# A change to a kernel

A Trainium2 kernel in Tile for eight cores. Each change is traced through the code before it is run; then its result is given, and at the end why.

## The inputs

From the reference program:

~~~python
D_MODEL = 1024
BATCH = 1
SEQ = 128
DEPTH = 2
DEC_BATCH = 1
DEC_SEQ = 512
PAST_LEN = 128
GRID_W = 64
EPS = 1e-6
H_A = 8
DK = 64
DV = 64
W_A = H_A * DV
QKV_W = 2 * H_A * DK + H_A * DV
CONV_K = 3
CHUNK = 64
W_B = 512
HY_ORDER = 2
HY_EMB = 33
HY_HID = 64
HY_DECAY_TARGET = 1e-2
HY_FAST_PCT = 0.3
HY_SLOW_PCT = 1.5
G_C = 8
DC = 64
W_C = G_C * DC
N_BRANCH = 3
D_FF = ((8 * D_MODEL + 3 * 256 - 1) // (3 * 256)) * 256
OFF_Z = QKV_W
OFF_B = OFF_Z + W_A
OFF_A = OFF_B + 2 * H_A
OFF_HY = OFF_A + 2 * H_A
OFF_FN = OFF_HY + (HY_ORDER + 1) * W_B
OFF_GATE = OFF_FN + W_C
D_IN = OFF_GATE + N_BRANCH * D_MODEL
kernel_name = "hybrid_deltanet_hyena_fnet_diffusion_step"
~~~

The reference program's inputs, by name, type and shape, before any split over the cores:

~~~text
x_prompt: bfloat16 [1, 128, 1024]
x_sample: bfloat16 [1, 512, 1024]
state_delta: bfloat16 [1, 2, 2, 8, 64, 64]
c: bfloat16 [1, 1024]
c_ctx: bfloat16 [1024]
w_mod: bfloat16 [2, 1024, 6144]
b_mod: bfloat16 [2, 6144]
norm1_g: bfloat16 [2, 1024]
norm2_g: bfloat16 [2, 1024]
w_in: bfloat16 [2, 1024, 7200]
conv_qkv: bfloat16 [2, 3, 1536]
a_log: bfloat16 [2, 2, 8]
dt_bias: bfloat16 [2, 2, 8]
norm_a: bfloat16 [2, 64]
conv_hy: bfloat16 [2, 3, 1536]
hy_w1: bfloat16 [2, 33, 64]
hy_b1: bfloat16 [2, 64]
hy_freq: bfloat16 [2, 64]
hy_w2: bfloat16 [2, 64, 64]
hy_b2: bfloat16 [2, 64]
hy_w3: bfloat16 [2, 64, 2048]
hy_bias: bfloat16 [2, 2, 512]
w_pa: bfloat16 [2, 512, 1024]
w_pb: bfloat16 [2, 512, 1024]
w_pc: bfloat16 [2, 512, 1024]
w_o: bfloat16 [2, 1024, 1024]
w_gu: bfloat16 [2, 1024, 5632]
w_down: bfloat16 [2, 2816, 1024]
norm_f: bfloat16 [1024]
~~~

## The kernel

This version passes the check below. Parts that the changes do not touch are left out, as marked.

~~~python
import math
import numpy as np
import ml_dtypes
import concourse.bass as bass
from concourse import mybir
F32 = mybir.dt.float32
BF = mybir.dt.bfloat16
AF = mybir.ActivationFunctionType
ALU = mybir.AluOpType
AX = mybir.AxisListType
ALL = [list(range(8))]
EPS = 1e-6
def input_shard_spec():
    c8 = ("core_a", "core_b", "hbm")
    return {
        "x_prompt": (None, c8, None),
        "x_sample": (None, c8, None),
        "w_mod": (None, c8, None),
        "c": (None, c8),
        "c_ctx": (c8,),
        "state_delta": (None, None, None, c8, None, None),
        "a_log": (None, None, c8),
        "dt_bias": (None, None, c8),
        "hy_bias": (None, None, c8),
    }
def _bf(a):
    return np.ascontiguousarray(np.asarray(a, np.float64).astype(np.float32)).astype(ml_dtypes.bfloat16)
def _f32(a):
    return np.ascontiguousarray(np.asarray(a, np.float64).astype(np.float32))
def _constants():
    c = {}
    i = np.arange(128)[:, None]
    j = np.arange(128)[None, :]
    NEG = -30000.0
# ... lines 35 to 55 left out
    def hy(L):
        n = 2 * L
        t = np.arange(L)
        w = np.pi * (2 * np.arange(L) + 1) / n
        ang = np.outer(t, w)
        fw = np.stack([np.cos(ang), np.sin(ang)], 0)
        iv = np.stack([np.cos(ang.T), np.sin(ang.T)], 0) * (2.0 / n)
        return fw, iv
    def fn(L):
        t = np.arange(L)
        ang = 2 * np.pi * (np.outer(t, t) % L) / L
        s = 1.0 / math.sqrt(64 * L)
        return np.stack([np.cos(ang) * s, -np.sin(ang) * s], 0)
    def pt(m, L):
        return m.reshape(2, L // 128, 128, L).transpose(2, 0, 1, 3).reshape(128, -1)
# ... lines 71 to 76 left out
    def zpos(L):
        t = np.linspace(0, 1, L)[:, None]
        wp = (2 * np.pi / L) * np.arange(L)[:, None]
        fr = np.linspace(1e-4, 15, 16)[None, :]
        return np.concatenate([t, np.cos(fr * wp), -np.sin(fr * wp)], 1)
# ... lines 82 to 84 left out
    dl = np.abs(np.linspace(math.log(1e-2) / 1.5, math.log(1e-2) / 0.3, 512))
    win = np.concatenate([np.exp(-np.linspace(0, 1, 512)[:, None] * dl), np.exp(-np.linspace(0, 1, 128)[:, None] * dl)], 0)
    win = win.reshape(5, 128, 8, 64).transpose(2, 1, 0, 3)
    c["win"] = _bf(win.reshape(8 * 128, 320))
    quarter = 256
    om = 1.0 / (10000.0 ** (np.arange(quarter) / quarter))
    tk = np.arange(512)
    def emb(pos):
        a = pos[:, None] * om[None]
        return np.concatenate([np.sin(a), np.cos(a)], 1)
# ... lines 95 to 102 left out
def kernel(tc, ins, outs):
    nc = tc.nc
    V, S, G, T, SP = nc.vector, nc.scalar, nc.gpsimd, nc.tensor, nc.sync
    C = {k: nc.inline_tensor(v, name="const_" + k) for k, v in _constants().items()}
    pid = SP.partition_id()
    with tc.sbuf_pool(name="cst", bufs=1) as cst, tc.sbuf_pool(name="wts", bufs=1) as wts, \
            tc.sbuf_pool(name="act", bufs=1) as act, tc.psum_pool(name="ps", bufs=1) as psp:
        def ps(name):
            return psp.tile([128, 512], F32, name=name, tag="ps", bufs=4)
        def psb(name):
            return psp.tile([128, 1024], BF, name=name, tag="ps", bufs=4)
        def pf(name):
            return psp.tile([128, 1024], F32, name=name, tag="pf", bufs=2)
        def pfb(name):
            return psp.tile([128, 2048], BF, name=name, tag="pf", bufs=2)
        NOS = mybir.DependencyInfo(mybir.DependencyClass.NoSync, mybir.DependencyReason.DATA)
        def later(a, b):
            tc.add_manual_dep(a.ins, b.ins.name, NOS, reason="order")
            return a
        def sb(shape, dt, name, tag=None, pool=act, bufs=None):
            kw = {}
            if bufs is not None:
                kw["bufs"] = bufs
            return pool.tile(shape, dt, name=name, tag=tag or name, **kw)
        def ct(shape, dt, name):
            return cst.tile(shape, dt, name=name, tag=name)
        DEP = mybir.DependencyInfo(mybir.DependencyClass.Sync, mybir.DependencyReason.DATA)
        loads = []
        NFLY = 5
        def wload(out, in_, after=None, bound=True):
            d = SP.dma_start(out=out, in_=in_)
            if bound and len(loads) >= NFLY:
                tc.add_manual_dep(d.ins, loads[-NFLY].ins.name, DEP, reason="bounded loads in flight")
            if after is not None:
                tc.add_manual_dep(d.ins, after.ins.name, DEP, reason="load window")
            loads.append(d)
            return d
        xt0 = sb([80, 1024], BF, "xt0", tag="yaa")
        craw = ct([128, 2], BF, "craw")
        S.dma_start(out=craw[:, 0:1], in_=ins["c"][:, :].rearrange("a p -> p a"))
        S.dma_start(out=craw[:, 1:2], in_=ins["c_ctx"][:].unsqueeze(1))
        S.dma_start(out=xt0[0:64, :], in_=ins["x_sample"][0, :, :])
        S.dma_start(out=xt0[64:80, :], in_=ins["x_prompt"][0, :, :])
# ... lines 146 to 149 left out
        wmA = sb([128, 2048], BF, "wmA", tag="wd", pool=wts, bufs=3)
# ... lines 151 to 154 left out
        S.dma_start(out=posc[:].rearrange("p a b -> p (a b)"), in_=C["posc"][:, :])
# ... lines 156 to 164 left out
        hyw2 = ct([128, 128], BF, "hyw2")
# ... lines 166 to 173 left out
        NSM = C["small"].shape[1]
        cs = ct([128, NSM], BF, "small")
        def blk(a, n=1):
            return cs[:, 128 * a:128 * (a + n)]
        LEGE = (blk(0), blk(1))
        GTLT = (blk(2), blk(3))
# ... lines 180 to 184 left out
        W_OFFS = [(1, 0, 512), (1, 64, 2080 + 1024), (0, 0, 0), (0, 64, 2080), (2, 0, 1024), (2, 64, 2080 + 512), (3, 0, 1536), (3, 64, 3616)]
        def load_win(l, after=None, js=range(8), old=None):
            if old is None:
                wab = sb([128, 8, 32], BF, f"wab{l}", tag="wab", pool=wts)
                wload(wab[:], ins["w_in"][l, :, 2048:2080].rearrange("(k p) n -> p k n", p=128), after)
                w = sb([128, 8, 4, 128], BF, f"win{l}", tag="win", pool=wts)
            else:
                w, wab = old
            for j in js:
                m, h, off = W_OFFS[j]
                wload(w[:, :, m, h:h + 64], ins["w_in"][l, :, bass.ds(pid * 64 + off, 64)].rearrange("(k p) n -> p k n", p=128), after)
            return w, wab
        def load_branch(l, after=None):
            wg = sb([128, 8, 3, 128], BF, f"wg{l}", tag="wg", pool=wts)
            for b in range(3):
                wload(wg[:, :, b, :], ins["w_in"][l, :, bass.ds(pid * 128 + 4128 + 1024 * b, 128)].rearrange("(k p) n -> p k n", p=128), after)
            wbc = sb([128, 8, 128], BF, f"wbc{l}", tag="wbc", pool=wts)
            wload(wbc[0:64, :, :], ins["w_pc"][l, :, bass.ds(pid * 128, 128)].rearrange("(r p) n -> p r n", p=64), after)
            wload(wbc[64:128, :, :], ins["w_pb"][l, :, bass.ds(pid * 128, 128)].rearrange("(r p) n -> p r n", p=64), after)
            wa = sb([128, 8, 128], BF, f"wa{l}", tag="wa", pool=wts)
            for h in range(2):
                wload(wa[64 * h:64 * h + 64, :, :], ins["w_pa"][l, :, bass.ds(pid * 128, 128)].rearrange("(r p) n -> p r n", p=64), after)
            return wg, wbc, wa
        def load_wo(l, after=None):
            w = sb([128, 8, 1024], BF, f"wo{l}", tag="wo", pool=wts)
            for k in range(8):
                wload(w[:, k, :], ins["w_o"][l, 128 * k:128 * k + 128, :], after)
            return w
        def load_gu(l, after=None):
            w = sb([128, 8, 2, 352], BF, f"wgu{l}", tag="wgu", pool=wts)
            for q in range(2):
                for h in range(2):
                    wload(w[:, 4 * q:4 * q + 4, h, :], ins["w_gu"][l, 512 * q:512 * q + 512, bass.ds(pid * 352 + 2816 * h, 352)].rearrange("(k p) n -> p k n", p=128), after)
            return w
        def load_down(l, q, after=None):
            if q < 3:
                w = sb([128, 8, 3, 256], BF, f"wd{l}{q}", tag="wd", pool=wts, bufs=3)
            else:
                w = sb([128, 8, 3, 256], BF, f"wd{l}{q}", tag="wo", pool=wts)
            wd = ins["w_down"][l, :, 256 * q:256 * q + 256].rearrange("(r f) n -> f r n", f=352)
            for m, kk in ((0, 128), (1, 128), (2, 96)):
                wload(w[0:kk, :, m, :], wd[128 * m:128 * m + kk, :, :], after)
            return w
        vrC = ct([18, 128], BF, "vrC")
        sel4 = ct([32, 4], F32, "sel4")
        def load_taps():
            SP.dma_start(out=sel4[:], in_=C["sel"][bass.ds(pid * 32, 32), :])
            for m, (qo, ho) in enumerate(((0, 0), (512, 1024), (1024, 512))):
                SP.dma_start(out=vrC[6 * m:6 * m + 6, 0:64],
                             in_=ins["conv_qkv"][:, :, bass.ds(pid * 64 + qo, 64)].rearrange("l k n -> (l k) n"))
                SP.dma_start(out=vrC[6 * m:6 * m + 6, 64:128],
                             in_=ins["conv_hy"][:, :, bass.ds(pid * 64 + ho, 64)].rearrange("l k n -> (l k) n"))
        def load_masks(after):
            d = SP.dma_start(out=cs[:], in_=C["small"][:, :])
            tc.add_manual_dep(d.ins, after.ins.name, DEP, reason="load window")
        win0 = load_win(0, None, range(2))
        load_taps()
        alog = ct([128, 2, 2], BF, "alog")
        dtb = ct([128, 2, 2], BF, "dtb")
        for dst, src in ((alog, "a_log"), (dtb, "dt_bias")):
            SP.dma_start(out=dst[:].rearrange("p a b -> p (a b)"), in_=ins[src][:, :, :].rearrange("a b c -> (a b c)").unsqueeze(0).to_broadcast([128, 4]))
        epst = ct([128, 1], F32, "epst")
        V.memset(epst[:], EPS)
        eps4 = ct([128, 1], F32, "eps4")
        V.memset(eps4[:], 4 * EPS)
        csil = ct([128, 2], BF, "csil")
        sil_ = S.activation(csil[:], craw[:], AF.Silu)
        S.dma_start(out=zpos[:], in_=C["zpos"][:, :])
# ... lines 253 to 260 left out
        V.tensor_tensor(x[:, 4:8, 0:64], pxv[:, 4:8, 0:64], posc[:], ALU.add)
        def mod_part(nm, w, n, copy):
            p = ps(f"pmod{nm}")
            for m in range(n):
                T.matmul(p[:, 2 * m:2 * m + 2], lhsT=w[:, 128 * m:128 * m + 128], rhs=csil[:], start=True, stop=True)
            mine = sb([128, 2 * n], F32, f"modown{nm}", tag="thv")
            copy(mine[:], p[:, 0:2 * n])
            return mine
        def mod_sum(eng, out, parts, bias, n):
            later(V.tensor_reduce(out.rearrange("p m c -> p (m c)"), parts.rearrange("p r f -> p f r"), AX.X, ALU.add), mod_sum.after) if mod_sum.after is not None else \
                V.tensor_reduce(out.rearrange("p m c -> p (m c)"), parts.rearrange("p r f -> p f r"), AX.X, ALU.add)
            eng.tensor_tensor(out, out, bias.unsqueeze(2).to_broadcast([128, n, 2]), ALU.add)
        mod_sum.after = None
        def allgather(dst, src):
            with tc.collective(replica_groups=ALL, shared_outs=[dst], sems=1) as cc:
                (r,) = cc.sems
                inc = cc.remote_dma_broadcast_einops(dst, src, remote_sem=r, repeat="R p f -> S p R f")
                cc.wait_inc(r, inc, acquire=[dst])
        def allgather2(pairs):
            with tc.collective(replica_groups=ALL, shared_outs=[d for d, _ in pairs], sems=len(pairs)) as cc:
                incs = [cc.remote_dma_broadcast_einops(d, src, remote_sem=r, repeat="R p f -> S p R f") for (d, src), r in zip(pairs, cc.sems)]
                for (d, _), r, inc in zip(pairs, cc.sems, incs):
                    cc.wait_inc(r, inc, acquire=[d])
        def alltoall(dst, src):
            with tc.collective(replica_groups=ALL, shared_outs=[dst], sems=1) as cc:
                (r,) = cc.sems
                inc = cc.remote_dma_broadcast_einops(dst, src, remote_sem=r, rearrange="R p S f -> S p R f")
                cc.wait_inc(r, inc, acquire=[dst])
        mods = [ct([128, 48, 2], F32, f"mods{l}") for l in range(2)]
        gains = [[ct([128, 8, 2], F32, f"gain{l}{n}") for n in range(2)] for l in range(2)]
        hg1 = [ct([128, 8, 2], F32, f"hg1{l}") for l in range(2)]
        vtB = ct([128, 32], F32, "vtB")
        vtD = ct([128, 11], F32, "vtD")
        def modv(l, j):
            return mods[l][:, 8 * j:8 * j + 8, :]
        def gain_of(l, n):
            row = 16 * n + 8 * l
            return V.scalar_tensor_tensor(gains[l][n][:], modv(l, 1 + 3 * n), 1.0, vtB[:, row:row + 8].unsqueeze(2).to_broadcast([128, 8, 2]), ALU.add, ALU.mult)
        junk = ct([128, 1], F32, "junk")
        def rsqrt_table(after):
            d = S.activation(junk[:], epst[:], AF.Abs_reciprocal_sqrt)
            if after is not None:
                later(d, after)
        rsqrt_table(sil_)
        mA_ = mod_part("A", wmA, 16, S.copy)
        mallA = sb([128, 8, 32], F32, "mallA", tag="kg")
        allgather(mallA[:], mA_[:])
        pvb = psb("pvB")
        T.transpose(pvb[:, 0:32], vrB[:, :], ident[0:32, 0:32])
        T.transpose(pvb[:, 32:128], vrM[:, :], ident[0:96, 0:96])
        V.tensor_copy(vtB[:], pvb[:, 0:32])
        V.tensor_copy(vtM[:], pvb[:, 32:128])
        mod_sum(V, mods[0][:, 0:16, :], mallA[:], vtM[:, 0:16], 16)
        gain0 = gain_of(0, 0)
        norm_last = []
        rms_last = []
        rms_pe = []
        ab_last = []
        ya_last = []
        f0_last = []
        ab_own = []
        FL = {}
        def warm(n, after, src=None):
            p = ps("warm")
            for _ in range(n):
                after = later(T.matmul(p[:, :], lhsT=ident, rhs=fws[:, 0, 0, :] if src is None else src, start=True, stop=True), after)
        def squares(nm):
            sq = sb([128, 8, 80], BF, f"sq{nm}", tag="z2")
            V.tensor_tensor(sq[:, 0:4, :], x[:, 0:4, :], x[:, 0:4, :], ALU.mult)
            S.activation(sq[:, 4:6, :], x[:, 4:6, :], AF.Square)
            S.activation(sq[:, 6:8, :], x[:, 6:8, :], AF.Square)
            return sq
        def rms(nm):
            sq = squares(nm)
            p = ps(f"prms{nm}")
            for k in range(8):
                rms_mm = T.matmul(p[:, 0:80], lhsT=ones, rhs=sq[:, k, :], start=(k == 0), stop=(k == 7))
            rms_pe.append(rms_mm)
            r = sb([128, 80], F32, f"rstd{nm}", tag="rstd")
            rms_last.append(S.activation(r[:], p[:, 0:80], AF.Abs_reciprocal_sqrt, bias=epst[:], scale=1.0 / 1024))
            return r
        def by_kind(eng, out, a, v, op, after=None):
            n = v.shape[1]
            for c, lo, hi in ((0, 0, 64), (1, 64, 80)):
                last = eng.tensor_tensor(out[:, :, lo:hi], a[:, :, lo:hi], v[:, :, c:c + 1].to_broadcast([128, n, hi - lo]), op)
                if after is not None:
                    later(last, after)
            return last
        def norm(nm, gain, shift, out, late=False):
            xr = sb([128, 8, 80], F32, f"xr{nm}", tag="XC")
            if not late:
                for hf in range(2):
                    c = slice(4 * hf, 4 * hf + 4)
                    by_kind(G, xr[:, c, :], x[:, c, :], gain[:, c, :], ALU.mult)
            r = rms(nm)
            rb = r[:].unsqueeze(1).to_broadcast([128, 4, 80])
            if late:
                for hf in range(2):
                    c = slice(4 * hf, 4 * hf + 4)
                    later(V.tensor_tensor(xr[:, c, :], x[:, c, :], rb, ALU.mult), gain0)
            if not late:
                G.tensor_tensor(xr[:, 4:8, :], xr[:, 4:8, :], rb, ALU.mult)
            for hf in range(2):
                c = slice(4 * hf, 4 * hf + 4)
                if late:
                    by_kind(V, xr[:, c, :], xr[:, c, :], gain[:, c, :], ALU.mult)
                elif hf == 0:
                    V.tensor_tensor(xr[:, c, :], xr[:, c, :], rb, ALU.mult)
                last = by_kind(V, out[hf], xr[:, c, :], shift[:, c, :], ALU.add, last if hf else None)
            norm_last.append(last)
        def norm_gather(nm, gain, shift, late=False, wab=None):
            own = [sb([128, 4, 80], BF, f"h{nm}{hf}", tag=f"h{hf}") for hf in range(2)]
            norm(nm, gain, shift, own, late)
            xs = [sb([128, 8, 4, 80], BF, f"xs{nm}{hf}", tag=f"xs{hf}") for hf in range(2)]
            pairs = [(xs[hf][:].rearrange("p r k t -> p r (k t)"), own[hf][:].rearrange("p k t -> p (k t)")) for hf in range(2)]
            aball = None
            if wab is not None:
                if not late:
                    warm(7, rms_pe[-1])
                p = ps(f"pab{nm}")
                for k in range(8):
                    i_ = T.matmul(p[0:32, 0:80], lhsT=wab[:, k, :], rhs=own[k // 4][:, k % 4, :], start=(k == 0), stop=(k == 7))
                ab_last.append(i_)
                if not late:
                    filters_spec(1, FL["hsd1"], i_)
                ab = sb([32, 80], F32, f"abown{nm}", tag="rstd")
                ab_own.append(later(V.tensor_copy(ab[:], p[0:32, 0:80]), norm_last[-1]))
                aball = [sb([32, 8, n], F32, f"aball{nm}{n}", tag={64: "yaa", 16: "MT"}[n]) for n in (64, 16)]
                pairs += [(aball[0][:], ab[:, 0:64]), (aball[1][:], ab[:, 64:80])]
            allgather2(pairs)
            return xs, aball
        fws = ct([128, 2, 4, 512], BF, "fws")
        ivs = ct([128, 2, 4, 512], BF, "ivs")
        fns = ct([128, 2, 4, 512], BF, "fns")
        smp = ct([128, 3, 2, 128], BF, "smp")
        fwp, ivp, fnp = smp[:, 0, :, :], smp[:, 1, :, :], smp[:, 2, :, :]
        win = ct([128, 5, 64], BF, "winc")
        hyw3 = ct([128, 4, 64], BF, "hyw3")
        hyb = ct([1, 2, 2, 64], BF, "hyb")
        nab = ct([128, 2, 64], BF, "nab")
        def load_consts():
            wload(smp[:].rearrange("p a b c -> p (a b c)"), C["smp"][:, :])
            wload(win[:].rearrange("p a b -> p (a b)"), C["win"][bass.ds(pid * 128, 128), :])
            for o in range(4):
                wload(hyw3[:, o, :], ins["hy_w3"][:, :, bass.ds(pid * 64 + 512 * o, 64)].rearrange("l h n -> (l h) n"))
            SP.dma_start(out=hyb[:], in_=ins["hy_bias"][:, :, :].unsqueeze(0))
            SP.dma_start(out=nab[:].rearrange("p a b -> p (a b)"), in_=ins["norm_a"][:, :].rearrange("a b -> (a b)").unsqueeze(0).to_broadcast([128, 128]))
        HC, HS = [], []
        def filters_a():
            pvd = psb("pvD")
            later(T.transpose(pvd[:, 0:11], vrD[:, :], ident[0:11, 0:11]), rms_pe[0])
            pb = pf("hpb")
            for c in (slice(0, 512), slice(512, 640)):
                h_ = later(T.matmul(pb[:, c], lhsT=hyw1[:].rearrange("a l h -> a (l h)"), rhs=zpos[:, c], start=True, stop=True), rms_pe[0])
            warm(4, ab_last[0], wmA[:, 0:512])
            later(S.copy(vtD[:], pvd[:, 0:11]), rms_last[0])
            fb = sb([128, 3], F32, "fb")
            S.mul(fb[:, 2:3], vtD[:, 9:10], 1.0 / (2 * math.pi))
            S.mul(fb[:, 0:1], vtD[:, 8:9], fb[:, 2:3])
            S.mul(fb[:, 1:2], vtD[:, 10:11], fb[:, 2:3])
            w2f = sb([128, 128], F32, "w2f", tag="on")
            later(S.copy(w2f[:], hyw2[:]), rms_last[0])
            MAGIC = 12582912.0
            def turns(pb, b, mark):
                y = sb([128, 640], F32, f"siny{b}", tag="XC")
                n = sb([128, 640], F32, f"sinn{b}", tag="tbx")
                later(V.tensor_scalar(y[:], pb[:, 0:640], fb[:, 2:3], fb[:, b:b + 1], ALU.mult, ALU.add), mark)
                V.tensor_scalar(n[:], y[:], MAGIC, None, ALU.add)
                return y, V.scalar_tensor_tensor(y[:], n[:], -MAGIC, y[:], ALU.add, ALU.subtract)
            h1 = sb([128, 640], F32, "hyh1", tag="gates")
            y, FL["v"] = turns(pb, 0, norm_last[0])
            S.activation(h1[:], y[:], AF.Sin, scale=-2 * math.pi)
            return h1, w2f, turns
        def filters_b(st, mark):
            h1, w2f, turns = st
            h2 = sb([128, 640], BF, "hyh2", tag="z2")
            with tc.high_priority():
                pb = pf("hpb2")
                for c in (slice(0, 512), slice(512, 640)):
                    later(T.matmul(pb[:, c], lhsT=w2f[:], rhs=h1[:, c], start=True, stop=True), mark)
                y, _ = turns(pb, 1, FL["v"])
                S.activation(h2[:], y[:], AF.Sin, scale=-2 * math.pi)
            return h2
        def filters_w3(l, after, tag, E=G):
            w3n = sb([128, 2, 256], BF, f"w3n{l}", tag=tag)
            for o in range(2):
                for sd in range(2):
                    for d in (E.tensor_copy(w3n[:, 0, 128 * sd + 64 * o:128 * sd + 64 * o + 64], hyw3[:, 2 * o, :]),
                              E.tensor_scalar(w3n[:, 1, 128 * sd + 64 * o:128 * sd + 64 * o + 64], hyw3[:, 2 * o + 1, :], (1.0, -1.0)[sd], None, ALU.mult)):
                        tc.add_manual_dep(d.ins, after.ins.name, DEP, reason="order")
            FL["w3"] = w3n
        def filters_c(l, st, mark):
            h2, w3n = st, FL["w3"]
            if True:
                hsd = sb([128, 5, 2, 2, 64], BF, f"hsd{l}", tag=("gates", "hsd")[l])
                lo = slice(64 * l, 64 * l + 64)
                for i0, n in ((0, 4), (4, 1)):
                    p = pf(f"phf{l}{i0}")
                    for i in range(i0, i0 + n):
                        c = 256 * (i - i0)
                        later(T.matmul(p[:, c:c + 256], lhsT=h2[lo, 128 * i:128 * i + 128], rhs=w3n[lo, 0, :], start=True, stop=False), mark)
                        T.matmul(p[:, c:c + 256], lhsT=h2[lo, 128 * i:128 * i + 128], rhs=w3n[lo, 1, :], start=False, stop=True)
                    V.tensor_tensor(hsd[:, i0:i0 + n, :, :, :].rearrange("p i a b c -> p i (a b) c"), p[:, 0:256 * n].rearrange("p (i a c) -> p i a c", i=n, a=4),
                                    win[:, i0:i0 + n, :].unsqueeze(2).to_broadcast([128, n, 4, 64]), ALU.mult)
                for i in (0, 4):
                    (G, V)[l].tensor_tensor(hsd[0:1, i, 0, :, :], hsd[0:1, i, 0, :, :], hyb[:, l, :, :], ALU.add)
            return hsd
        def filters_spec(l, hsd, after=None):
            hc = ct([128, 2, 5, 64], BF, f"HC{l}")
            hs = ct([128, 2, 5, 64], BF, f"HS{l}")
            for q, dst in ((0, hc), (1, hs)):
                p = pf(f"phk{l}{q}")
                for kt in range(4):
                    for tt in range(4):
                        i_ = T.matmul(p[:, 128 * kt:128 * kt + 128], lhsT=fws[:, q, tt, 128 * kt:128 * kt + 128],
                                      rhs=hsd[:, tt, q, :, :].rearrange("p a b -> p (a b)"), start=(tt == 0), stop=(tt == 3))
                        if after is not None:
                            later(i_, after)
                T.matmul(p[:, 512:640], lhsT=fwp[:, q, :], rhs=hsd[:, 4, q, :, :].rearrange("p a b -> p (a b)"), start=True, stop=True)
                S.copy(dst[:].rearrange("p o k c -> p k o c"), p[:, 0:640].rearrange("p (k o c) -> p k o c", k=5, o=2))
            HC.append(hc)
            HS.append(hs)
        stout = ct([128, 2, 64], BF, "stout")
        pj = [ct([128, 640], BF, f"pj{m}") for m in range(4)]
        nega = ct([128, 2, 2], F32, "nega")
        dtf = ct([128, 2, 2], F32, "dtf")
        vtC = ct([128, 18], F32, "vtC")
        def mixers(l, xs, W, extra):
            win_w = W["win"]
            mark = {}
            dg = sb([128, 9, 128], BF, f"diag{l}", tag="hsd")
            for m in (1, 0, 2):
                for tp in range(3):
                    row = m * 6 + l * 3 + tp
                    d_ = (G, V)[l].tensor_scalar(dg[:, 3 * m + tp, :], ident, vtC[:, row:row + 1], None, ALU.mult)
                    if l == 1:
                        later(d_, norm_last[-1])
            def rp(k):
                return xs[k // 4][:, :, k % 4, 64:80]
            def rs(k):
                return xs[k // 4][:, :, k % 4, 0:64]
            def proj(m, rows, lhs):
                p = pf(f"pj{l}{m}")
                FL["k"] = []
                first = None
                for k in range(8):
                    i_ = T.matmul(p[0:rows, 0:512].rearrange("p (a b) -> p a b", a=8), lhsT=lhs(k), rhs=rs(k), start=(k == 0), stop=(k == 7))
                    T.matmul(p[0:rows, 512:640].rearrange("p (a b) -> p a b", a=8), lhsT=lhs(k), rhs=rp(k), start=(k == 0), stop=(k == 7))
                    FL["k"].append(i_)
                    first = first or i_
                return p, first
            def pj_in(m, copy):
                p, first = proj(m, 128, lambda k: win_w[:, k, m, :])
                if m == 1:
                    extra(first)
                return p, copy(pj[m][:], p[:, 0:640])
            def conv(m, copy):
                p = pf(f"cv{l}{m}")
                for a, b in ((0, 512), (512, 640)):
                    T.matmul(p[:, a:b], lhsT=dg[:, 3 * m + 1, :], rhs=pj[m][:, a:b], start=True, stop=False)
                    T.matmul(p[:, a + 1:b], lhsT=dg[:, 3 * m, :], rhs=pj[m][:, a:b - 1], start=False, stop=False)
                    i_ = T.matmul(p[:, a:b - 1], lhsT=dg[:, 3 * m + 2, :], rhs=pj[m][:, a + 1:b], start=False, stop=True)
                c = sb([128, 640], BF, f"cv{l}{m}", tag=f"cv{m}")
                if m == 1:
                    silu2(V, c, p, "k", "tbx")
                    copy(c[64:128, :], p[64:128, 0:640])
                else:
                    copy(c[:], p[:, 0:640])
                    silu2(V, c, c, "q v"[m], "UW")
                return c, i_
            def silu2(E, c, p, nm, tag):
                th = sb([64, 640], F32, f"th{nm}{l}", tag=tag)
                S.activation(th[:], p[0:64, 0:640], AF.Tanh, scale=0.5)
                if E is G:
                    G.tensor_tensor(th[:], th[:], p[0:64, 0:640], ALU.mult)
                    return G.tensor_tensor(c[0:64, :], th[:], p[0:64, 0:640], ALU.add)
                return E.scalar_tensor_tensor(c[0:64, :], th[:], 1.0, p[0:64, 0:640], ALU.add, ALU.mult)
            def rsqrt(nm, y, a):
                I32 = mybir.dt.int32
                h = sb([128, 5], F32, f"nh{nm}{l}", tag=f"nh{nm}")
                t = sb([128, 5], F32, f"nt{nm}{l}", tag=f"nt{nm}")
                V.tensor_scalar(y.bitcast(I32), a.bitcast(I32), -0.5, float(0x5f3759df), ALU.mult, ALU.add)
                V.tensor_scalar(h[:], a, -0.5, None, ALU.mult)
                for _ in range(2):
                    V.tensor_tensor(t[:], y, y, ALU.mult)
                    V.tensor_tensor(t[:], t[:], h[:], ALU.mult)
                    last = V.scalar_tensor_tensor(y, t[:], 1.5, y, ALU.add, ALU.mult)
                return last
            _, kin = pj_in(1, V.tensor_copy)
            if l == 0:
                FL["b"] = filters_b(FL["a"], FL["k"][3])
            if l == 0:
                later(G.tensor_scalar(nab[:], nab[:], 0.5, None, ALU.mult), kin)
            aball = W["aball"]
            pab = ps(f"pab{l}")
            for i in range(5):
                lhs = (aball[0][:, 2 * i:2 * i + 2, :] if i < 4 else aball[1][:]).rearrange("p a b -> p (a b)")
                T.matmul(pab[:, 4 * i:4 * i + 4], lhsT=lhs, rhs=sel4[:], start=True, stop=True)
            if l == 0:
                later(V.tensor_scalar(nega[:], nega[:], -1.0, None, ALU.mult), kin)
                later(V.tensor_copy(dtf[:], dtb[:]), kin)
            y = sb([128, 4, 5], F32, f"aby{l}", tag="aby")
            V.tensor_tensor(y[:, 2:4, :], pab[:, 0:20].rearrange("p (i c) -> p c i", c=4)[:, 2:4, :],
# ... lines 564 to 567 left out
            gb = sb([128, 2, 5], BF, f"gb{l}", tag="gb")
            V.tensor_tensor(gb[:], sp[:], nega[:, l, :].unsqueeze(2).to_broadcast([128, 2, 5]), ALU.mult)
            beta = sb([128, 2, 5], F32, f"beta{l}", tag="beta")
            later(S.activation(beta[:], y[:, 0:2, :], AF.Tanh, scale=0.5), spi)
            V.tensor_scalar(beta[:], beta[:], 0.5, 0.5, ALU.mult, ALU.add)
            ck, _ = conv(1, S.copy)
            gG = sb([128, 10, 128], BF, f"gG{l}", tag="gG")
            for d in range(2):
# ... lines 576 to 584 left out
            eg = sb([128, 25], F32, f"eg{l}", tag="eg")
            later(S.activation(eg[:], pg[:, 0:25], AF.Exp), spi)
            egc = eg[:, 0:10].rearrange("p (d i) -> p d i", d=2)
            egl = eg[:, 10:20].rearrange("p (d i) -> p d i", d=2)
            E = sb([128, 10, 128], BF, f"E{l}", tag="E")
            ET = sb([128, 10, 128], BF, f"ET{l}", tag="ET")
            A = E
            def decay_part(isT, g, v):
                n = 4 if g < 2 else 2
                lst = [(g, i) for i in range(4)] if g < 2 else [(0, 4), (1, 4)]
                osl = slice(5 * g, 5 * g + 4) if g < 2 else slice(4, 10, 5)
                mm = (mA, mQ)[isT]
                mm = mm[:, g:g + 1, :].to_broadcast([128, 4, 128]) if g < 2 else mm
                if isT:
                    T.matmul(v, lhsT=ident, rhs=mm, start=True, stop=False)
                for j, (d, i) in enumerate(lst):
                    if isT == 0:
                        T.matmul(v[:, j, :], lhsT=LEGE[d], rhs=gG[:, 5 * d + i, :], start=True, stop=True)
                    else:
                        T.matmul(v[:, j, :], lhsT=gG[:, 5 * d + i, :], rhs=LEGE[d], start=False, stop=(j == n - 1))
                later(S.activation((E, ET)[isT][:, osl, :], v, AF.Exp), spi)
            def decay_ps(isT, g):
                n = 4 if g < 2 else 2
                decay_part(isT, g, ps(f"pD{l}{g}{isT}")[:, 0:128 * n].rearrange("p (a b) -> p a b", a=n))
            for g in range(3):
# ... lines 610 to 628 left out
            for d in range(2):
                for i in range(5):
                    kk = pp[:, 0:128] if i == 4 else pkk[:, 128 * i:128 * i + 128]
                    A_ = V.scalar_tensor_tensor(A[:, 5 * d + i, :], kk, bp[:, d, i:i + 1], E[:, 5 * d + i, :], ALU.mult, ALU.mult)
            V.scalar_tensor_tensor(s2[:], bp[:], -1.0, egc, ALU.mult, ALU.mult)
            decay_ps(1, 2)
            X = [sb([128, 5, 128], BF, f"X{l}{d}", tag=f"X{d}") for d in range(2)]
# ... lines 636 to 639 left out
            def sel(ap, s, b):
                w = 1 << s
                return ap.rearrange("p j (a two c) -> p (j a) two c", two=2, c=w)[:, :, b, :]
            def self_(ap, s, b):
                w = 1 << s
                return ap.rearrange("p (a two c) -> p a two c", two=2, c=w)[:, :, b, :]
            def lvl_y(s, d):
                w, b = 1 << s, 1 - d
                pY = ps(f"pY{l}{s}{d}")
                for j in range(5):
                    rhs = self_(ident, s, b) if s == 0 else self_(X[d][:, j, :], s, b)
                    T.matmul(pY[:, 64 * j:64 * j + 64].rearrange("p (a c) -> p a c", c=w), lhsT=A[:, 5 * d + j, :], rhs=rhs, start=True, stop=True)
                Ym = sb([128, 5, 64], BF, f"Ym{l}{s}{d}", tag=f"Ym{d}", bufs=2)
                V.tensor_tensor(Ym[:], pY[:, 0:320].rearrange("p (j c) -> p j c", j=5), lvl[s][d].unsqueeze(1).to_broadcast([128, 5, 64]), ALU.mult)
                return Ym
# ... lines 655 to 670 left out
            def lvl_w(s, d):
                w, b = 1 << s, 1 - d
                pW = ps(f"pW{l}{s}{d}")
                for j in range(5):
                    T.matmul(pW[:, 64 * j:64 * j + 64].rearrange("p (a c) -> p a c", c=w), lhsT=X[d][:, j, :], rhs=self_(ident, s, 1 - b), start=True, stop=True)
                S.copy(sel(Wt[d][:], s, 1 - b), pW[:, 0:320].rearrange("p (a c) -> p a c", c=w))
# ... lines 677 to 717 left out
            RH = sb([128, 10, 128], BF, f"RH{l}", tag="gG")
            kg = sb([128, 10, 64], BF, f"kg{l}", tag="kg")
            qg = sb([128, 2, 4, 64], BF, f"qg{l}", tag="qg")
            def bc(a, d, n=5):
                return a[:, d, 0:n].unsqueeze(2).to_broadcast([128, n, 64])
# ... lines 723 to 737 left out
            def forward(o, src):
                Z = sb([128, 5, 2, 64], BF, f"Z{l}{o}", tag="Z")
# ... lines 740 to 749 left out
                PQ = sb([128, 2, 5, 64], BF, f"PQ{l}{o}", tag="PQ")
# ... lines 751 to 759 left out
            PQ = forward(0, thv)
# ... lines 761 to 783 left out
            PQ = forward(1, zt2)
# ... lines 785 to 787 left out
            XC = sb([128, 5, 2, 64], BF, f"XC{l}", tag="XCf")
# ... lines 789 to 803 left out
            def chain():
                UW = sb([128, 10, 128], BF, f"UW{l}", tag="UW")
# ... lines 806 to 821 left out
                MT = sb([128, 4, 64], BF, f"MT{l}", tag="MT")
# ... lines 823 to 831 left out
                QT = sb([128, 4, 128], BF, f"QT{l}", tag="QT")
# ... lines 833 to 893 left out
        def residual(p, mo, g, c):
            t = sb([128, 2, 80], F32, f"res{mo}", tag="res", bufs=2)
            by_kind(V, t[:], p[:, c:c + 160].rearrange("p (m t) -> p m t", m=2), g[:, mo:mo + 2, :], ALU.mult)
            V.tensor_tensor(x[:, mo:mo + 2, :], x[:, mo:mo + 2, :], t[:], ALU.add)
        def layer(l, win_, br, prep):
            W = {"win": win_[0], "wab": win_[1]}
# ... lines 900 to 906 left out
            P = {}
# ... lines 908 to 923 left out
                def rest():
                    P["wd"] = [load_down(l, q, first) for q in range(3)]
                    if l == 1:
                        P["wgu"] = load_gu(l, first)
# ... lines 928 to 937 left out
            ybca = sb([128, 8, 640], BF, f"ybca{l}", tag="win", pool=wts)
# ... lines 939 to 980 left out
            if l == 0:
                filters_w3(1, ya_last[0], "Z", G)
                FL["hsd1"] = filters_c(1, FL["b"], last_bc)
            wo = P["wo"]
            gain, wgu = gains[l][1], P["wgu"]
            own = [sb([128, 4, 80], BF, f"hb{l}{hf}", tag=f"h{hf}") for hf in range(2)]
            sq = sb([128, 8, 80], BF, f"sqb{l}", tag="z2")
            shb = sb([128, 8, 2], BF, f"shb{l}", tag="shb")
            later(V.tensor_copy(shb[:], modv(l, 3)), last_tcc)
            wsb = sb([128, 6, 2], F32, f"wsb{l}", tag="wsb")
            def w_shift(m):
                kk = (128, 128, 96)[m]
                p = ps(f"pws{l}{m}")
                for hh in range(2):
                    for k in range(8):
                        T.matmul(p[0:kk, 2 * hh:2 * hh + 2], lhsT=wgu[:, k, hh, 128 * m:128 * m + kk], rhs=shb[:, k, :], start=(k == 0), stop=(k == 7))
                V.tensor_copy(wsb[0:kk, 2 * m:2 * m + 2, :].rearrange("p a b -> p (a b)"), p[0:kk, 0:4])
            if l == 1:
                for m in range(3):
                    w_shift(m)
            else:
                warm(5, last_bc)
            for m2 in range(4):
                p = ps(f"pwo{l}{m2}")
# ... lines 1005 to 1012 left out
            if l == 0:
                w_shift(0)
            else:
                warm(3, wo_)
            p = ps(f"prmsb{l}")
            for k in range(8):
                i_ = T.matmul(p[:, 0:80], lhsT=ones, rhs=sq[:, k, :], start=(k == 0), stop=(k == 7))
            rms_pe.append(i_)
            rr_ = sb([128, 80], F32, f"rstdb{l}", tag="rstd")
            S.activation(rr_[:], p[:, 0:80], AF.Abs_reciprocal_sqrt, bias=epst[:], scale=1.0 / 1024)
            xs2 = [sb([128, 8, 4, 80], BF, f"xsb{l}{hf}", tag=f"xs{hf}") for hf in range(2)]
            rall = sb([128, 8, 80], F32, f"rall{l}", tag="XC")
            allgather2([(xs2[hf][:].rearrange("p r k t -> p r (k t)"), own[hf][:].rearrange("p k t -> p (k t)")) for hf in range(2)] + [(rall[:], rr_[:])])
            kinds = ((0, slice(0, 512), slice(0, 64)), (1, slice(512, 640), slice(64, 80)))
            if l == 0:
                w_shift(1)
                w_shift(2)
            else:
                warm(3, rms_pe[-1])
            ars = []
            first = None
            for m, kk in ((0, 128), (1, 128), (2, 96)):
                pg_, pu_ = pf(f"pg_{l}{m}"), pf(f"pu_{l}{m}")
                for k0 in (0, 4):
                    for hh, dst in ((0, pg_), (1, pu_)):
                        for k in range(k0, k0 + 4):
                            i_ = T.matmul(dst[0:kk, 0:512].rearrange("p (a b) -> p a b", a=8), lhsT=wgu[:, k, hh, 128 * m:128 * m + kk], rhs=xs2[k // 4][:, :, k % 4, 0:64], start=(k == 0), stop=(k == 7))
                            T.matmul(dst[0:kk, 512:640].rearrange("p (a b) -> p a b", a=8), lhsT=wgu[:, k, hh, 128 * m:128 * m + kk], rhs=xs2[k // 4][:, :, k % 4, 64:80], start=(k == 0), stop=(k == 7))
                            first = first or i_
                if m == 0:
                    P["wd"].append(load_down(l, 3, first))
# ... lines 1044 to 1049 left out
                def by_core(ap):
                    return ap.rearrange("p (a b) -> p a b", a=8)
# ... lines 1052 to 1063 left out
            after_ff(l)
            pd = [ps(f"pdn{l}{hf}") for hf in range(4)]
            g2 = modv(l, 5)
            for m, kk in ((0, 128), (1, 128), (2, 96)):
                for mo in range(8):
                    wd = P["wd"][mo // 2]
                    for r in range(8):
                        T.matmul(pd[mo // 2][:, 80 * (mo % 2):80 * (mo % 2) + 80], lhsT=wd[0:kk, r, m, 128 * (mo % 2):128 * (mo % 2) + 128], rhs=ars[m][0:kk, r, :],
                                 start=(m == 0 and r == 0 and mo % 2 == 0), stop=(m == 2 and r == 7 and mo % 2 == 1))
                    if m == 2 and mo % 2 == 1:
                        residual(pd[mo // 2], mo - 1, g2, 0)
            return nxt if l == 0 else None
        P1 = {}
        def mod_rest(after):
            w0, w1 = P1["w"]
            p = ps("pmodR")
            mine = sb([128, 160], F32, "modownR", tag="thv")
            for m in range(80):
                w, c = (w0, m) if m < 32 else (w1, m - 32)
                later(T.matmul(p[:, 2 * m:2 * m + 2], lhsT=w[:, 128 * c:128 * c + 128], rhs=csil[:], start=True, stop=True), after)
            V.tensor_copy(mine[:], p[:, 0:160])
            P1["rest"]()
            return mine
        def mixers_(l, xs, W, window):
            return mixers(l, xs, W, window)
        def prep0(first):
            wload(fws[:, 0, :, :].rearrange("p b c -> p (b c)"), C["fws"][:, 0:2048], first)
            wload(fws[:, 1, :, :].rearrange("p b c -> p (b c)"), C["fws"][:, 2048:4096], first)
            wload(ivs[:].rearrange("p a b c -> p (a b c)"), C["ivs"][:, :], first)
            wload(fns[:].rearrange("p a b c -> p (a b c)"), C["fns"][:, :], first)
        def after_ff(l):
            if l == 0:
                return
            sall = sb([128, 8, 128], BF, "sall", tag="yaa")
            allgather(sall[:], stout[:].rearrange("p a b -> p (a b)"))
            for ll in range(2):
                for d in range(2):
                    SP.dma_start(out=outs[2][0, ll, d, :, :, :].rearrange("h a b -> a h b"), in_=sall[64 * d:64 * d + 64, :, 64 * ll:64 * ll + 64])
        def tables():
            pvc = psb("pvC")
            later(T.transpose(pvc[:, 0:18], vrC[:, :], ident[0:18, 0:18]), ab_last[0])
            S.copy(vtC[:], pvc[:, 0:18])
            later(S.activation(nega[:], alog[:], AF.Exp), rms_last[0])
        w1, b1 = layer(0, win0, None, prep0)
        layer(1, w1, b1, lambda first: None)
        yb = sb([128, 8, 80], BF, "yfin", tag="ybc")
        py = psb("pyf")
        for hf in range(2):
            c = slice(4 * hf, 4 * hf + 4)
            G.tensor_tensor(yb[:, c, :], x[:, c, :], vtD[:, 4 * hf:4 * hf + 4].unsqueeze(2).to_broadcast([128, 4, 80]), ALU.mult)
        sq = squares("f")
        pr = ps("prmsf")
        for k in range(8):
            T.matmul(pr[0:80, 0:1], lhsT=sq[:, k, :], rhs=ones[:, 0:1], start=(k == 0), stop=(k == 7))
        r = sb([80, 1], F32, "rstdf", tag="rstd")
        S.activation(r[:], pr[0:80, 0:1], AF.Abs_reciprocal_sqrt, bias=epst[0:80, :], scale=1.0 / 1024)
        for k in range(8):
            T.transpose(py[0:80, 128 * k:128 * k + 128], yb[:, k, :], ident)
        yt = sb([80, 2, 512], BF, "yt", tag="gates")
        for hf in range(2):
            V.tensor_scalar(yt[:, hf, :], py[0:80, 512 * hf:512 * hf + 512], r[:], None, ALU.mult)
        yall = [sb([80, 8, 512], BF, f"yall{hf}", tag=("wgu", "win")[hf], pool=wts) for hf in range(2)]
        allgather2([(yall[hf][:], yt[:, hf, :]) for hf in range(2)])
        for hf in range(2):
            cols = slice(512 * hf, 512 * hf + 512)
            S.dma_start(out=outs[0][0, :, cols].rearrange("(r t) n -> t r n", t=16), in_=yall[hf][64:80, :, :])
            SP.dma_start(out=outs[1][0, :, cols].rearrange("(r t) n -> t r n", t=64), in_=yall[hf][0:64, :, :])
~~~

## The check

Each version is built for the chip and then run in the instruction-level simulator with its race detector on. The run must end, and the outputs must be finite and agree with the reference within bounds. A version can fail by a data race, a semaphore race, a deadlock, NaN or inf, wrong values, a read of memory that it has not written, or a refusal by the build. The simulator fills memory that was never written with NaN and refuses most reads of bytes that still belong to an earlier tile. Tile gives a tile its slot at its first write; tiles of one tag take their slots in the order in which the code first writes them, while other ready work may be reordered; a deadlock over slots is found when the kernel is built. The race detector takes semaphore waits and drains, with what follows from them, as order. Queue order serves between TensorE's matmuls and transposes, except in the row-tile case below; on another engine it does not order a compute instruction's write after an earlier compute instruction's read, whatever the distance. It also counts as data races, when nothing orders them, two engines on one PSUM bank and 32-partition quadrant, reads included; two matmuls from different row tiles of one tiling mode into one bank and quadrant; and two Pool instructions in which different Q7 cores both read or both write the same 16 partitions, the cores being counted from each operand's start partition. A wait on an engine's compute instruction covers its earlier compute instructions. Most reads of SBUF or PSUM bytes last written under another tensor's name are refused, padding included.

## Change 1, to the kernel above

~~~diff
--- before.py
+++ after.py
@@ -3,6 +3,7 @@
 import ml_dtypes
 import concourse.bass as bass
 from concourse import mybir
+from concourse.libnrt import PhysicalAddress, crosses_d2d, dma_engine_bitmask_d2d, dma_engine_full_bitmask
 F32 = mybir.dt.float32
 BF = mybir.dt.bfloat16
 AF = mybir.ActivationFunctionType
@@ -312,6 +313,7 @@
         V.tensor_copy(vtM[:], pvb[:, 32:128])
         mod_sum(V, mods[0][:, 0:16, :], mallA[:], vtM[:, 0:16], 16)
         gain0 = gain_of(0, 0)
+        nega = ct([128, 2, 2], F32, "nega")
         norm_last = []
         rms_last = []
         rms_pe = []
@@ -371,6 +373,8 @@
         def norm_gather(nm, gain, shift, late=False, wab=None):
             own = [sb([128, 4, 80], BF, f"h{nm}{hf}", tag=f"h{hf}") for hf in range(2)]
             norm(nm, gain, shift, own, late)
+            if late:
+                FL["pre"] = filters_pre()
             xs = [sb([128, 8, 4, 80], BF, f"xs{nm}{hf}", tag=f"xs{hf}") for hf in range(2)]
             pairs = [(xs[hf][:].rearrange("p r k t -> p r (k t)"), own[hf][:].rearrange("p k t -> p (k t)")) for hf in range(2)]
             aball = None
@@ -380,7 +384,11 @@
                 p = ps(f"pab{nm}")
                 for k in range(8):
                     i_ = T.matmul(p[0:32, 0:80], lhsT=wab[:, k, :], rhs=own[k // 4][:, k % 4, :], start=(k == 0), stop=(k == 7))
+                    if late and k == 3:
+                        warm(1, i_, wmA[:, 0:512])
                 ab_last.append(i_)
+                if late:
+                    warm(3, i_, wmA[:, 0:512])
                 if not late:
                     filters_spec(1, FL["hsd1"], i_)
                 ab = sb([32, 80], F32, f"abown{nm}", tag="rstd")
@@ -406,20 +414,25 @@
             SP.dma_start(out=hyb[:], in_=ins["hy_bias"][:, :, :].unsqueeze(0))
             SP.dma_start(out=nab[:].rearrange("p a b -> p (a b)"), in_=ins["norm_a"][:, :].rearrange("a b -> (a b)").unsqueeze(0).to_broadcast([128, 128]))
         HC, HS = [], []
-        def filters_a():
+        def filters_pre():
             pvd = psb("pvD")
             later(T.transpose(pvd[:, 0:11], vrD[:, :], ident[0:11, 0:11]), rms_pe[0])
             pb = pf("hpb")
             for c in (slice(0, 512), slice(512, 640)):
                 h_ = later(T.matmul(pb[:, c], lhsT=hyw1[:].rearrange("a l h -> a (l h)"), rhs=zpos[:, c], start=True, stop=True), rms_pe[0])
-            warm(4, ab_last[0], wmA[:, 0:512])
+            warm(4, h_, wmA[:, 0:512])
             later(S.copy(vtD[:], pvd[:, 0:11]), rms_last[0])
             fb = sb([128, 3], F32, "fb")
             S.mul(fb[:, 2:3], vtD[:, 9:10], 1.0 / (2 * math.pi))
             S.mul(fb[:, 0:1], vtD[:, 8:9], fb[:, 2:3])
-            S.mul(fb[:, 1:2], vtD[:, 10:11], fb[:, 2:3])
+            f_ = S.mul(fb[:, 1:2], vtD[:, 10:11], fb[:, 2:3])
             w2f = sb([128, 128], F32, "w2f", tag="on")
-            later(S.copy(w2f[:], hyw2[:]), rms_last[0])
+            f_ = later(S.copy(w2f[:], hyw2[:]), f_)
+            n_ = later(S.activation(nega[:], alog[:], AF.Exp), f_)
+            later(S.activation(junk[:], epst[:], AF.Sin), n_)
+            return pb, fb, w2f
+        def filters_a():
+            pb, fb, w2f = FL["pre"]
             MAGIC = 12582912.0
             def turns(pb, b, mark):
                 y = sb([128, 640], F32, f"siny{b}", tag="XC")
@@ -482,7 +495,6 @@
             HS.append(hs)
         stout = ct([128, 2, 64], BF, "stout")
         pj = [ct([128, 640], BF, f"pj{m}") for m in range(4)]
-        nega = ct([128, 2, 2], F32, "nega")
         dtf = ct([128, 2, 2], F32, "dtf")
         vtC = ct([128, 18], F32, "vtC")
         def mixers(l, xs, W, extra):
@@ -1103,7 +1115,6 @@
             pvc = psb("pvC")
             later(T.transpose(pvc[:, 0:18], vrC[:, :], ident[0:18, 0:18]), ab_last[0])
             S.copy(vtC[:], pvc[:, 0:18])
-            later(S.activation(nega[:], alog[:], AF.Exp), rms_last[0])
         w1, b1 = layer(0, win0, None, prep0)
         layer(1, w1, b1, lambda first: None)
         yb = sb([128, 8, 80], BF, "yfin", tag="ybc")
@@ -1123,7 +1134,22 @@
         for hf in range(2):
             V.tensor_scalar(yt[:, hf, :], py[0:80, 512 * hf:512 * hf + 512], r[:], None, ALU.mult)
         yall = [sb([80, 8, 512], BF, f"yall{hf}", tag=("wgu", "win")[hf], pool=wts) for hf in range(2)]
-        allgather2([(yall[hf][:], yt[:, hf, :]) for hf in range(2)])
+        with tc.collective(replica_groups=ALL, shared_outs=[t[:] for t in yall], sems=2) as cc:
+            for arm in tc.SwitchCoreId([mybir.EngineType.Pool], n=128):
+                me, root = arm.logical % 8, arm.logical - arm.logical % 8
+                def place(logical):
+                    for pnc in range(8):
+                        pa = PhysicalAddress.from_phys(arm.pa.host_device_id * 8 + pnc, node_id=arm.node_id_4)
+                        if pa.to_logical() == logical:
+                            return pa
+                def mask(a, b):
+                    return dma_engine_bitmask_d2d() if crosses_d2d(a.pnc, b.pnc) else dma_engine_full_bitmask()
+                to = place(root)
+                for hf in range(2):
+                    cc.remote_dma(yall[hf][:, me, :], yt[:, hf, :], remote_sem=cc.sems[hf], pid=to.pnc, routing_id=to.rid, dma_engine_mask=mask(arm.pa, to))
+                if me == 0:
+                    for hf in range(2):
+                        cc.wait_inc(cc.sems[hf], sum(mask(place(root + r), to).bit_count() for r in range(8)), acquire=[yall[hf][:]])
         for hf in range(2):
             cols = slice(512 * hf, 512 * hf + 512)
             S.dma_start(out=outs[0][0, :, cols].rearrange("(r t) n -> t r n", t=16), in_=yall[hf][64:80, :, :])
~~~

### Trace

**Step 1. The diff, hunk by hunk.**
- Import: four address and DMA-mask helpers.
- `nega` moves up, before `norm_last`; same shape, same `cst` pool. Its old line goes.
- `norm_gather`: in the late case it calls `filters_pre()` after `norm`. It adds `warm(1, ...)` inside the `pab` chain at k = 3 and `warm(3, ...)` after it (tag `ps`, 4 slots).
- `filters_a` splits: the `pvD` transpose, the two `hpb` matmuls, `vtD`, `fb` and `w2f` go to `filters_pre`, with Exp into `nega` and a Sin into `junk`.
- `tables()` loses its Exp into `nega`.
- The final `allgather2` becomes a `tc.collective` with two semaphores and a `SwitchCoreId` on Pool, sending to `root` alone; only `me == 0` waits.

**Step 2. Names and values in `filters_pre`.** Is every input ready when it is called? `norm(...)` has just run `rms`, so `rms_pe[0]` and `rms_last[0]` exist. `h_` is set by the loop before `warm(4, h_, wmA[:, 0:512])`, which no longer needs `ab_last[0]`. `vtD` and `junk` are made before `norm_gather`, `alog` is loaded beside `dtb`, and `zpos` by `S.dma_start`. `vrD`, `hyw1` and part of the initial loading are left out, but the old body read the same names. The function is looked up when `layer` runs, after every definition. `return pb, fb, w2f` feeds `pb, fb, w2f = FL["pre"]`.

**Step 3. `nega`.** Does it still get its value before `nega * -1`? The Exp is traced in `filters_pre`, and `later(V.tensor_scalar(nega[:], nega[:], -1.0, ...), kin)` is traced in `mixers(0, ...)`. Tile therefore sees a write followed by an access by another engine on one tile and sets the semaphore. The removed Exp had no other reader before that. The new order `f_`, Exp, Sin is on one ScalarE queue and makes no cycle.

**Step 4. PSUM slots.** Late order on tag `ps` is `prms`, `pvD`, `warm`, `pab`, `warm` (opened at k = 3), `warm`. Could the inner `warm` hold up the open `pab`? The fifth tile takes the slot of `prms`, freed by the ScalarE rsqrt, which does not depend on `pab`. The sixth takes that of `pvD`, freed by `S.copy(vtD...)`, also independent. Four 2 KiB slots suffice.

The inner warm matmul has `start=True`. Per the Trainium skill's PSUM page, that clears bits over its own 2 KiB bank in the written quadrants. `pab` sits in another bank, so its partial sum at k = 3 stays. `hpb` holds one of two `pf` slots until `turns` reads it. The late branch of `norm_gather` opens no other `pf` tile, and `filters_spec` there is under `not late`. The exact call lines in `layer` are left out.

**Step 5. SBUF tags.** `w2f` in `on` is first written earlier than before; other users of `on` come in the mixers, later in the code. `wmA` is a rhs for more matmuls; `load_down` reuses `wd` only after release of its readers. The Sin into `junk` reads `epst`, 1e-6, finite. `f_` rebinding changes only an ordering edge. These places close.

**Step 6. The new collective, sender by sender.** With `root = arm.logical - arm.logical % 8`, logical 0 gives me 0, root 0; logical 3 gives me 3, root 0; logical 7 gives me 7, root 0. Every core executes, for hf = 0 and 1:
`cc.remote_dma(yall[hf][:, me, :], yt[:, hf, :], remote_sem=cc.sems[hf], pid=to.pnc, ...)`.
The source is `[80, 512]` BF and the destination slice `[80, 512]`, so shapes agree. `yt` is written by `V.tensor_scalar` in both halves over all 80 rows. At the root, slots r = 0..7 come from the eight senders, so all of `[80, 8, 512]` is filled.

**Step 7. Semaphore count.** The root waits for the sum over r of `mask(place(root + r), to).bit_count()`. Each sender uses `mask(arm.pa, to)`, the same function on the same pair, if `place(arm.logical)` agrees with `arm.pa`. So sent and expected counts match whichever masks hold. One semaphore per half means increments of hf 0 cannot meet the wait of hf 1. On cores 1 to 7 nothing increments these semaphores and nothing waits. No hang follows from the count.

**Step 8. Who writes `yall` on cores 1 to 7?** The old call repeated each source to every core (`repeat="R p f -> S p R f"`) and every core ran `cc.wait_inc(r, inc, acquire=[d])`. In the new code the destination core is `to`, always the root. Core 3 writes slot 3 of core 0's `yall` and nothing in its own SBUF; no other core addresses core 3 either. Its two `yall` tiles receive zero bytes of 80 × 8 × 512 elements each.

**Step 9. Who reads it there?** The lines after the collective stand outside the `SwitchCoreId` and outside `if me == 0`:
`S.dma_start(out=outs[0]..., in_=yall[hf][64:80, :, :])` and
`SP.dma_start(out=outs[1]..., in_=yall[hf][0:64, :, :])`.
They are in the common instruction stream, on ScalarE and SP, while the switch names Pool only. Core 3 thus reads partitions 0 to 79 of both tiles.

**Step 10. What lies in those bytes?** `yall[0]` has tag `wgu` and `yall[1]` tag `win`, each with one buffer. On core 3 the `wgu` slot was last written by `load_gu(1, ...)`, and the `win` slot by `ybca1`. 8 × 512 × 2 = 8192 bytes per partition fall inside `wgu` (8 × 2 × 352 × 2 = 11264) and inside `ybca` (8 × 640 × 2 = 10240). So the reads meet bytes that still carry `wgu1` or `ybca1`, not `yall`.

Does `shared_outs=[t[:] for t in yall]` close it? That declares the tiles to Tile, which may order the reads after the collective, but it moves no byte on core 3. The check refuses most reads of bytes last written under another tensor's name. Whether the outputs of cores 1 to 7 are compared does not matter to that refusal.

**Step 11. Weighing.** Steps 2 to 5 leave the filter move sound, and step 7 balances the semaphore. Step 9's read on seven cores happens on every schedule, and no printed line guards it. It is a stale read before it is a value mismatch. The doubt left is whether the collective's declared outputs count as written on cores that receive nothing. The expected failure is a refused read of `yall` on a non-root core, in the output DMAs.

Verdict before the run: it reads memory that it has not written, or goes out of bounds (chance of passing: 22 in 100).

### Result

The version read memory that it had not written, or went out of bounds.

~~~text
concourse.bass_interp.WorkerFailure: Worker process crashed during simulation: 3 (exit code 1), 4 (exit code 1), 5 (exit code 1), 6 (exit code 1), 7 (exit code 1)
Worker 3 raised RuntimeError: Attempt to read data for sbuf tensor yall0_3970 (id: 363) accessed memory that's potentially conflicting with
- wgu1_2360 (line 127, id: 238)
~~~

## Trying a fix

Steps 8 to 10 found this fault. Worker 3's read of yall0 meets wgu1, the earlier tenant of the one `wgu` slot; workers 4 to 7 crashed too. The repair confines both output DMAs to the core that receives the slices.

~~~diff
--- before.py
+++ after.py
@@ -1151,6 +1151,8 @@
                     for hf in range(2):
                         cc.wait_inc(cc.sems[hf], sum(mask(place(root + r), to).bit_count() for r in range(8)), acquire=[yall[hf][:]])
-        for hf in range(2):
-            cols = slice(512 * hf, 512 * hf + 512)
-            S.dma_start(out=outs[0][0, :, cols].rearrange("(r t) n -> t r n", t=16), in_=yall[hf][64:80, :, :])
-            SP.dma_start(out=outs[1][0, :, cols].rearrange("(r t) n -> t r n", t=64), in_=yall[hf][0:64, :, :])
+        for arm in tc.SwitchCoreId([mybir.EngineType.Pool], n=128):
+            if arm.logical % 8 == 0:
+                for hf in range(2):
+                    cols = slice(512 * hf, 512 * hf + 512)
+                    G.dma_start(out=outs[0][0, :, cols].rearrange("(r t) n -> t r n", t=16), in_=yall[hf][64:80, :, :])
+                    G.dma_start(out=outs[1][0, :, cols].rearrange("(r t) n -> t r n", t=64), in_=yall[hf][0:64, :, :])
~~~

Only the root's arm now reads `yall`, and there all eight slices have landed under the announced count, so no core reads the old `wgu1` or `ybca1` bytes. The switch names Pool, so the four DMAs move to that queue. Two risks remain: a check that compares `outs[0]` and `outs[1]` on every core would find them unwritten on seven, and the build may refuse DMAs or empty arms in this switch. The first risk weighs most. Chance of passing: 56 in 100.

The patched version passed the check.

The run confirms that reading `yall` on the root alone is enough; it was not run on a chip. The patch cures the fault. It gives up storing `outs[0]` and `outs[1]` on the other seven cores, which this check accepts, and the split of those stores over the ScalarE and SP queues, since all four now go through Pool. `sall` is still gathered to every core, so its reads need no such mending. The moved filter work was not tested alone.

## Why change 1 failed

The deciding rule, stated by the check, is that most reads of SBUF or PSUM bytes last written under another tensor's name are refused. `shared_outs=` moves no bytes.

Before the change, `allgather2` wrote all eight slices of both `yall` tiles on every core, and `acquire=[d]` made the common output DMAs wait for them.

On a chip (not run) the root's output would be the same, and the others would store stale bytes; only the checker objects.

The trace in hindsight. The forecast before the first run was right, by the real cause. Steps 8 to 10 decided it.

Step 7 is false in "On cores 1 to 7 nothing increments these semaphores and nothing waits": the join pads the other arms up to the largest count, and dependents after the join wait for it. As called here, `cc.wait_inc` itself only declares the count and holds no engine, so step 1's "only `me == 0` waits" is false too: in the failing version the waiting is done by the later accesses of `yall`, the output DMAs, on every core. This does not alter the verdict. In the patched version those DMAs stand in the root's arm alone.

The open doubt in step 11 is settled: declared outputs do not count as written. That `yall[1]` meets `ybca1` is not shown by the message. 8192, 11264 and 10240 recount correctly.

To carry over. When a broadcast is narrowed to a gather at one root, check on every other core which instruction writes the destination tile under its own name before the common code after the collective reads it.
